# A change to a kernel

A Trainium2 kernel in raw Bass. Each change is traced through the code before it is run; then its result is given, and at the end why.

## The inputs

From the reference program:

~~~python
D_MODEL = 2048
BATCH = 1
SEQ = 256
DEPTH = 1
PLE_DIM = 256
ATTN_HEADS = 8
ATTN_HEAD_DIM = 128
ATTN_WIDTH = ATTN_HEADS * ATTN_HEAD_DIM
MOBA_BLOCK = 256
MOBA_TOPK = 3
MOBA_Q_BLOCK = 128
REL_BUCKETS = 32
REL_MAX_DISTANCE = 128
SSM_D_INNER = D_MODEL
SSM_HEAD_DIM = 64
SSM_HEADS = SSM_D_INNER // SSM_HEAD_DIM
SSM_GROUPS = 4
SSM_STATE = 128
SSM_CONV = 4
SSM_CHUNK = 256
SSM_CONV_DIM = SSM_D_INNER + 2 * SSM_GROUPS * SSM_STATE
SC_WIDTH = D_MODEL // 2
SC_CONV = 3
N_BRANCHES = 3
D_FF = 4 * D_MODEL
IN_PROJ_WIDTH = 3 * ATTN_WIDTH + SSM_D_INNER + SSM_CONV_DIM + SSM_HEADS + 3 * SC_WIDTH + N_BRANCHES * D_MODEL
NORM_EPS = 1e-6
NEG_INF = -1e30
kernel_name = "hybrid_moba_ssd_shortconv_trunk"
_drawn_inputs = setup_inputs
def setup_inputs(seed: int = 0) -> dict:
    key = jax.random.key(seed)
    ks = jax.random.split(key, 32)
    def w(k, fan_in, fan_out):
        return jax.random.normal(k, (DEPTH, fan_in, fan_out), jnp.float32) * fan_in ** -0.5
    def gain(k, width):
        return 1.0 + 0.05 * jax.random.normal(k, (DEPTH, width), jnp.float32)
    u = jax.random.uniform(ks[8], (DEPTH, SSM_HEADS), jnp.float32)
    dt0 = jnp.exp(u * (math.log(0.1) - math.log(0.001)) + math.log(0.001))
    return {
        "x": jax.random.normal(ks[0], (BATCH, SEQ, D_MODEL), jnp.float32),
        "p": jax.random.normal(ks[1], (DEPTH, BATCH, SEQ, PLE_DIM), jnp.float32),
        "rel_bias": 0.5 * jax.random.normal(ks[2], (REL_BUCKETS, ATTN_HEADS), jnp.float32),
        "g_mix_pre": gain(ks[3], D_MODEL),
        "w_in": w(ks[4], D_MODEL, IN_PROJ_WIDTH),
        "ssm_conv_w": jax.random.normal(ks[5], (DEPTH, SSM_CONV, SSM_CONV_DIM), jnp.float32) * SSM_CONV ** -0.5,
        "ssm_conv_b": 0.01 * jax.random.normal(ks[6], (DEPTH, SSM_CONV_DIM), jnp.float32),
        "ssm_dt_bias": dt0 + jnp.log(-jnp.expm1(-dt0)),
        "ssm_a_log": jnp.log(jax.random.uniform(ks[9], (DEPTH, SSM_HEADS), jnp.float32, 1.0, 16.0)),
        "ssm_d": 1.0 + 0.1 * jax.random.normal(ks[10], (DEPTH, SSM_HEADS), jnp.float32),
        "ssm_norm_g": gain(ks[11], SSM_D_INNER),
        "sc_conv_w": jax.random.normal(ks[12], (DEPTH, SC_CONV, SC_WIDTH), jnp.float32) * SC_CONV ** -0.5,
        "w_br_attn": w(ks[13], ATTN_WIDTH, D_MODEL),
        "w_br_ssm": w(ks[14], SSM_D_INNER, D_MODEL),
        "w_br_conv": w(ks[15], SC_WIDTH, D_MODEL),
        "w_out": w(ks[16], D_MODEL, D_MODEL),
        "g_mix_post": gain(ks[17], D_MODEL),
        "g_mlp_pre": gain(ks[18], D_MODEL),
        "w_mlp_up": w(ks[19], D_MODEL, D_FF),
        "w_mlp_down": w(ks[20], D_FF, D_MODEL),
        "g_mlp_post": gain(ks[21], D_MODEL),
        "g_ple_pre": gain(ks[22], D_MODEL),
        "w_ple_gate": w(ks[23], D_MODEL, D_MODEL),
        "w_ple_proj": w(ks[24], PLE_DIM, D_MODEL),
        "g_ple_post": gain(ks[25], D_MODEL),
    }
def setup_inputs(seed=0):
    import zlib
    import numpy as np
    out = dict(_drawn_inputs(seed))
    spreads = {}
    factors = {'ssm_conv_b': 8.0, 'g_ple_pre': 5.77}
    for name, (base, spread) in spreads.items():
        noise = np.random.default_rng([zlib.crc32(name.encode()), seed]).standard_normal(out[name].shape)
        drawn = base * np.exp(spread * noise) if base else spread * noise
        out[name] = __import__('jax').numpy.asarray(drawn.astype(out[name].dtype))
    for name, factor in factors.items():
        out[name] = (out[name] * factor).astype(out[name].dtype)
    return out
~~~

## The kernel

This version passes the check below. Parts that the changes do not touch are left out, as marked.

~~~python
from contextlib import ExitStack
import numpy as np
import concourse.bass as bass
from concourse import mybir
F32 = mybir.dt.float32
F32R = mybir.dt.float32r
ALU = mybir.AluOpType
ACT = mybir.ActivationFunctionType
AX = mybir.AxisListType
ds = bass.ds
P = 128
T = 256
D = 2048
DT = D // P
# ... lines 15 to 23 left out
STAGES = [
# ... lines 25 to 32 left out
    ("gm", 56, 4),
# ... lines 34 to 41 left out
UNIT0, BLOCK0 = {}, {}
_u = _b = 0
for _name, _units, _blocks in STAGES:
    UNIT0[_name], BLOCK0[_name] = _u, _b
# ... lines 46 to 60 left out
def build(nc, wstream, x_in, x_tok_in, p_in, consts_in, heads_in, rel_in, gains_in, dt_in, out):
# ... lines 62 to 64 left out
    def place(name, shape, dt=F32, where=None):
        size = 4 * int(np.prod(shape[1:]))
        if where is None:
            where = at[0]
            at[0] += (size + 31) // 32 * 32
        return nc.alloc_sbuf_tensor_at(name, shape, dt, offset=where)
    def region(kib):
        where = at[0]
# ... lines 73 to 79 left out
    x_tok = place("x_tok", [P, 2, D], where=x_region)
    act1 = place("act1", [P, DT, 2, T], F32R)
    w1 = region(16)
    merged = place("merged", [P, 2, D], where=w1)
    y = place("y", [P, 2, D], where=w1)
# ... lines 85 to 97 left out
    gain_mix = place("gain_mix", [P, D], where=w2)
    w3 = region(48)
    y_att = place("y_att", [P, 8, 2, T], F32R, where=w3)
    act0 = place("act0", [P, DT, 2, T], F32R, where=w3 + 16384)
    conv = place("conv", [P, 32, T], where=w3 + 16384)
    bc = place("bc", [P, 8, T], where=w3 + 16384)
    cb = place("cb", [P, GROUPS, CAUSAL], where=w3)
    a_rows = place("a_rows", [P, GROUP_HEADS, T], where=w3 + 6144)
    dtv = place("dt", [SSM_HEADS, T], where=w3 + 14336)
    a_cum = place("a_cum", [SSM_HEADS, T], where=w3 + 15360)
    t0 = w3 + 16384 + 8192
    decay = [place("decay0", [P, 4, CAUSAL], where=t0), place("decay1", [P, 4, CAUSAL], where=w2 + 24576)]
    xs = place("xs", [P, 4, T], where=t0 + 6144)
    z = place("z", [P, 4, T], where=t0 + 10240)
    xdt = place("xdt", [P, 2, 512], where=t0 + 14336)
    mask = place("mask", [P, CAUSAL], where=t0 + 18432)
    dt_tok = place("dt_tok", [P, 2, SSM_HEADS], where=t0 + 19968)
    a_tok = place("a_tok", [P, 2, SSM_HEADS], where=t0 + 20224)
    s_abs = place("s_abs", [SSM_HEADS, T], where=t0)
    s_exp = place("s_exp", [SSM_HEADS, T], where=t0 + 1024)
    s_log = place("s_log", [SSM_HEADS, T], where=t0 + 2048)
    s_dif = place("s_dif", [SSM_HEADS, T], where=t0 + 3072)
    s_one = place("s_one", [SSM_HEADS, T], where=t0 + 4096)
    s_a = place("s_a", [SSM_HEADS, T], where=t0 + 5120)
    ah = place("ah", [SSM_HEADS, 1], where=t0 + 20480)
    act3 = place("act3", [P, DT, 2, T], F32R, where=w3)
    emb = place("emb", [P, 2, D], where=w3 + 32768)
# ... lines 125 to 130 stand in the diff
    right = place("right", [P, 2, 2, T], where=block_region)
    rowbuf = place("rowbuf", [P, 2, 512], where=block_region)
    ev = place("ev", [P, 2, 2, T])
    squares_region = region(4)
    group_sq = place("group_sq", [P, 4, T], where=squares_region)
    squares = place("squares", [P, 2, 512], where=squares_region)
    dt_w = place("dt_w", [P, DT, SSM_HEADS], where=squares_region)
    dt_wg = place("dt_wg", [P, DT, SSM_HEADS], where=squares_region + 2048)
    dt_parts = place("dt_parts", [P, T], where=squares_region)
    pT = place("p_T", [P, 2, T])
    p_act = place("p_act", [P, 2, 2, T], F32R)
    rg = place("rg", [P, T])
    dt_raw = place("dt_raw", [SSM_HEADS, T])
    rs = place("rs", [P, T])
    ident = place("ident", [P, P])
    ones = place("ones", [P, P])
    consts = place("consts", [P, CONSTS])
    head_consts = place("head_consts", [SSM_HEADS, 2])
# ... lines 149 to 159 left out
    with ctx:
        def sem(name):
            return ctx.enter_context(nc.semaphore(name))
# ... lines 163 to 166 left out
        hi_ready, lo_ready, unit_done = sem("hi_ready"), sem("lo_ready"), sem("unit_done")
        right_copied, block_done = sem("right_copied"), sem("block_done")
# ... lines 169 to 177 left out
        bias_filled, bias_stored, bias_loaded = sem("bias_filled"), sem("bias_stored"), sem("bias_loaded")
        x_squared, x_sq_added, x_summed = sem("x_squared"), sem("x_sq_added"), sem("x_summed")
        var_ready, std_ready, rs_ready = sem("var_ready"), sem("std_ready"), sem("rs_ready")
        normed, normed_hi, normed_lo = sem("normed"), sem("normed_hi"), sem("normed_lo")
        x_tok_loaded, mix_gain_loaded, gains_loaded = (
            sem("x_tok_loaded"), sem("mix_gain_loaded"), sem("gains_loaded"))
        post_squared, post_gained, post_added, post_var, post_std, post_inverse = (
            sem("post_squared"), sem("post_gained"), sem("post_added"), sem("post_var"), sem("post_std"),
            sem("post_inverse"))
        pre_squared, pre_added, pre_var, pre_std, pre_inverse = (
            sem("pre_squared"), sem("pre_added"), sem("pre_var"), sem("pre_std"), sem("pre_inverse"))
        x_new, turned, turned_hi, turned_lo = sem("x_new"), sem("turned"), sem("turned_hi"), sem("turned_lo")
        emb_copied = sem("emb_copied")
        head_staged, scores_done = sem("head_staged"), sem("scores_done")
        logits_ready, negmax_ready, exp_ready = sem("logits_ready"), sem("negmax_ready"), sem("exp_ready")
        denom_inv, probs_ready, probsT_done = sem("denom_inv"), sem("probs_ready"), sem("probsT_done")
        probsT_copied = sem("probsT_copied")
        pv_done, y_att_hi = sem("pv_done"), sem("y_att_hi")
# ... lines 196 to 201 stand in the diff
        a_ready, a_stored, tok_done, tok_copied = sem("a_ready"), sem("a_stored"), sem("tok_done"), sem("tok_copied")
        a_rows_loaded = [sem("a_rows_loaded0"), sem("a_rows_loaded1")]
        seg_ready = [sem("seg_ready0"), sem("seg_ready1")]
        decay_ready = [sem("decay_ready0"), sem("decay_ready1")]
        mix_ready = [sem("mix_ready0"), sem("mix_ready1")]
        xs_taps, xs_ready, xsT_done, xdt_ready = sem("xs_taps"), sem("xs_ready"), sem("xsT_done"), sem("xdt_ready")
        y_done, z_ready, y_skipped, y_gated = sem("y_done"), sem("z_ready"), sem("y_skipped"), sem("y_gated")
        group_squared, group_summed = sem("group_squared"), sem("group_summed")
        squares_added = sem("squares_added")
        group_var, group_std_ready, group_rs = sem("group_var"), sem("group_std_ready"), sem("group_rs")
        y_normed, y_ssm_hi, y_ssm_lo = sem("y_normed"), sem("y_ssm_hi"), sem("y_ssm_lo")
        p_hi, p_split = sem("p_hi"), sem("p_split")
        up_summed, hidden_hi = sem("up_summed"), sem("hidden_hi")
        ple_gate, emb_scaled, ple_gated, ple_squared, ple_gained = (
            sem("ple_gate"), sem("emb_scaled"), sem("ple_gated"), sem("ple_squared"), sem("ple_gained"))
        tile_done = sem("tile_done")
        ple_added, ple_var, ple_std, ple_inverse = (
            sem("ple_added"), sem("ple_var"), sem("ple_std"), sem("ple_inverse"))
        out_ready, out_stored = sem("out_ready"), sem("out_stored")
        block = ctx.enter_context(nc.Block())
        def two(tensor, i):
            return tensor[:, ds(2 * i, 2)]
        BRANCHES = 8
        NORM_AT = (10, 12, 14, 15)
        UNCOPIED = BRANCHES + 1
        UP_COPIES = BLOCK0["gm"] - UNCOPIED
        gate = ev.rearrange("p a b t -> p (a b t)").rearrange("p (k n) -> p k n", k=2)
        def m_bank(j, odd):
            return bank[4 + j % 2 * 2 + odd].rearrange("p (a t) -> p a t", a=2)
        NEXT = ("mlp", "ple")
        def turned_tile(kt):
            return bank[4 + kt // 4 % 2 * 2 + kt % 2][:, kt // 2 % 2 * T:kt // 2 % 2 * T + T]
        OUT_PARTS = ((0, 0, 1024), (0, 1024, 1024), (1, 0, 1024), (1, 1024, 512), (1, 1536, 512))
        @block.sync
        def _(sp):
            def load_x(i):
                sp.dma_start(xT[:, 4 * i:4 * i + 4, :], x_in[:, 4 * i:4 * i + 4, :]).then_inc(x_loaded[i], 16)
            def load_w(n):
                sp.dma_start(raw[:, n, :], wstream[n]).then_inc(w_loaded[n], 16)
            sp.dma_start(consts[:, 0:DT], consts_in[:, 0:DT]).then_inc(gain_loaded, 16)
# ... lines 242 to 267 left out
        def _(act):
            def split_hi(e, c):
# ... lines 270 to 273 left out
                act.activation(whi[:, s, :], raw[:, s, :], ACT.Copy).then_inc(hi_ready, 1)
# ... lines 275 to 278 left out
            def copy_right(ue, uc, be, bc_):
                g = bc_ % 2
                act.wait_ge(unit_done, ue + (uc + 1))
                if bc_ >= 2 or not isinstance(be, int):
                    act.wait_ge(block_done, be + (bc_ - 1))
                act.activation(right[:, g], pair[g][:, :, T:2 * T], ACT.Copy).then_inc(right_copied, 1)
            def split_normed(j):
                for b in (2 * j, 2 * j + 1):
                    act.wait_ge(normed, b + 1)
                    act.activation(act1[:, 2 * b:2 * b + 2, 0, :], ev[:, b % 2], ACT.Copy)\
                       .then_inc(normed_hi, 1)
            def split_x(first, end):
                for kt in range(first, end):
                    act.activation(act0[:, kt, 0, :], xT[:, kt, :], ACT.Copy,
# ... lines 293 to 296 left out
            def copy_v(b):
# ... lines 298 to 300 left out
                for t in range(2):
                    i = act.activation(v_tok[:, t, 512 * b:512 * b + 512], pair[b][:, t, :], ACT.Copy,
                                       scale=rs_col[:, t:t + 1])
                i.then_inc(v_copied, 1)
            def sigmoid_gate(ue, uc, de, done):
                act.wait_ge(unit_done, ue + (uc + 1))
                act.wait_ge(block_done, de + done)
# ... lines 308 to 315 left out
            act.activation(whi[:, 0, 0:512], raw[:, 0, 0:512], ACT.Copy).then_inc(first_hi, 1)
            act.activation(whi[:, 0, 512:1024], raw[:, 0, 512:1024], ACT.Copy).then_inc(hi_ready, 1)
# ... lines 318 to 341 left out
            U, B = UNIT0["qk"], BLOCK0["qk"]
# ... lines 343 to 353 left out
            U, B = UNIT0["att"], BLOCK0["att"]
            with act.Fori(0, 8) as h:
                for c in range(8):
# ... lines 357 to 363 left out
                    if c == 6:
                        act.wait_ge(pv_done, h + 1)
                        act.activation(y_att[:, ds(h, 1), 0, :], bank[7][:, 0:T], ACT.Copy)\
# ... lines 367 to 369 left out
            for name in ("ga", "gc"):
                U, B = UNIT0[name], BLOCK0[name]
                with act.Fori(0, 4) as it:
                    for c in range(12):
# ... lines 374 to 376 left out
                        if c == 7 and name == "ga":
                            act.wait_ge(sc_gated, it + 1)
                            act.activation(y_sc[:, ds(it * 2, 2), 0, :], conv[:, ds(it * 2 + 8, 2), :],
                                           ACT.Copy).then_inc(sc_hi, 1)
            U, B = UNIT0["xs"], BLOCK0["xs"]
# ... lines 382 to 394 left out
            U, B = UNIT0["ssd"], BLOCK0["ssd"]
# ... lines 396 to 412 left out
            def group_hi(g):
                act.wait_ge(y_normed, g + 1)
                act.activation(act2[:, ds(g * 4, 4), 0, :], z[:, :, :], ACT.Copy).then_inc(y_ssm_hi, 1)
            def group(g, first=False, last=False):
                for c in range(16):
# ... lines 418 to 430 left out
                            act.wait_ge(y_done, g * 2 + 1)
                        segments(g + 1, 0, c - 13)
                    if c == 4 and not first:
                        group_hi(g - 1)
                    if c % 4 == 3 and not (last and c > 8):
                        copy_right(g * 16, U + c, g * 4, B + c // 4)
                    if c == 6:
                        act.wait_ge(xs_taps, g * 4 + 4)
                        act.activation(xs[:, :, :], xs[:, :, :], ACT.Silu).then_inc(xs_ready, 1)
                    if c == 12:
                        act.wait_ge(block_done, g * 4 + (B + 2))
                        act.activation(z[:, :, :], z[:, :, :], ACT.Silu).then_inc(z_ready, 1)
                    if c == 15:
                        act.wait_ge(y_gated, g + 1)
                        act.activation(group_sq[:, :, :], z[:, :, :], ACT.Square).then_inc(group_squared, 1)
            group(0, first=True)
            with act.Fori(1, GROUPS - 1) as g:
                group(g)
# ... lines 449 to 458 stand in the diff
                if c == 1:
# ... lines 460 to 467 stand in the diff
            act.activation(p_act[:, :, 0, :], pT[:, :, :], ACT.Copy).then_inc(p_hi, 1)
            act.activation(scrap[:, 0:1], ones[:, 0:1], ACT.Sqrt)
            def post_squares(k, b, src):
                if b:
                    act.wait_ge(post_squared, 8 * k + 2 * b)
                elif k:
                    act.wait_ge(pre_squared, 4)
                for t in range(2):
                    act.activation(squares[:, t, :], src[:, t, :], ACT.Square,
                                   accum_out=post_parts[:, t, b:b + 1]).then_inc(post_squared, 1)
            def pre_squares(k, j):
                act.wait_ge(x_new, 4 * k + j + 1)
                if j:
                    act.wait_ge(pre_squared, 4 * k + j)
                else:
                    act.wait_ge(post_squared, 8 * k + 8)
                for t in range(2):
                    i = act.activation(squares[:, t, :], x_tok[:, t, 512 * j:512 * j + 512], ACT.Square,
                                       accum_out=pre_parts[:, t, j:j + 1])
                i.then_inc(pre_squared, 1)
            def turned_split(k, j, gain):
                for kt in range(4 * j, 4 * j + 4):
# ... lines 490 to 493 left out
                    act.activation(act1[:, kt, 0, :], turned_tile(kt), ACT.Copy,
                                   scale=consts[:, gain + kt:gain + kt + 1]).then_inc(turned_hi, 1)
            def emb_copy(i):
                act.wait_ge(unit_done, UNIT0[f"emb{i}"] + 1)
                src = ps[:, 6:8, :] if i % 2 else pair[BLOCK0[NEXT[i // 2]] % 2]
                act.activation(emb[:, :, 512 * i:512 * i + 512], src, ACT.Copy).then_inc(emb_copied, 1)
# ... lines 500 to 507 left out
            U, B = UNIT0["out"], BLOCK0["out"]
            for b in range(4):
                for c in range(8):
                    step(0, U + 8 * b + c)
                    if b == 0 and c == 3:
                        split_merged(3)
# ... lines 514 to 516 left out
            def hidden(be, b):
                act.wait_ge(block_done, be + (BLOCK0["mlp"] + b + 1))
                act.activation(act2[:, 2 * b:2 * b + 2, 0, :], ev[:, b % 2], ACT.Copy).then_inc(hidden_hi, 1)
            def quarter(e, be, first=False, last_=False):
                U, B = UNIT0["mlp"], BLOCK0["mlp"]
# ... lines 522 to 536 left out
                for b in range(4):
                    for c in range(8):
                        step(e, U + 32 + 8 * b + c)
                    if last_:
                        act.wait_ge(block_done, be + B + 8 + b + 1)
# ... lines 542 to 547 left out
            U, B = UNIT0["ple"], BLOCK0["ple"]
# ... lines 549 to 598 left out
        def _(dve):
            def split_lo(e, c):
                s = c % SLOTS
                dve.wait_ge(hi_ready, e + (c + 1))
                dve.tensor_tensor(wlo[:, s, :], raw[:, s, :], whi[:, s, :], ALU.subtract)\
# ... lines 604 to 608 left out
            def sum_to(dst, be, bc_, signal, uncopied=0):
                g = bc_ % 2
                dve.wait_ge(right_copied, be + (bc_ + 1 - uncopied))
                dve.tensor_tensor(dst, pair[g][:, :, 0:T], right[:, g], ALU.add).then_inc(signal, 1)
            def column(i):
                return consts[:, ds(i, 1)]
            def norm_x(j):
# ... lines 616 to 624 left out
                for b in (2 * j, 2 * j + 1):
                    dve.wait_ge(normed_hi, b + 1)
                    dve.tensor_tensor(act1[:, 2 * b:2 * b + 2, 1, :], ev[:, b % 2],
                                      act1[:, 2 * b:2 * b + 2, 0, :], ALU.subtract).then_inc(normed_lo, 1)
            def rest_x(first, end):
                for kt in range(first, end):
                    dve.wait_ge(x_hi, kt + 1)
                    dve.scalar_tensor_tensor(act0[:, kt, 1, :], xT[:, kt, :],
                                             consts[:, G_MIX_PRE + kt:G_MIX_PRE + kt + 1], act0[:, kt, 0, :],
                                             ALU.mult, ALU.subtract).then_inc(x_lo, 1)
# ... lines 635 to 644 left out
            dve.tensor_tensor(wlo[:, 0, 0:512], raw[:, 0, 0:512], whi[:, 0, 0:512], ALU.subtract)\
               .then_inc(first_lo, 1)
            dve.wait_ge(hi_ready, 1)
            dve.tensor_tensor(wlo[:, 0, 512:1024], raw[:, 0, 512:1024], whi[:, 0, 512:1024], ALU.subtract)\
# ... lines 649 to 655 left out
            for c in range(16):
# ... lines 657 to 666 left out
                if c == 9:
                    dve.wait_ge(x_summed, 1)
                    dve.tensor_scalar(rs_col[:, :], bank[5][:, 0:2], 1.0 / D, EPS, ALU.mult, ALU.add)\
                       .then_inc(col_var, 1)
                    dve.tensor_scalar(rs[:, :], bank[4][:, 0:T], 1.0 / D, EPS, ALU.mult, ALU.add)\
# ... lines 672 to 680 left out
            U, B = UNIT0["qk"], BLOCK0["qk"]
            dve.wait_ge(normed_lo, 8)
            for c in range(8):
                step(0, U + c)
                if c % 4 == 3:
                    sum_to(qk[:, 2 * (c // 4):2 * (c // 4) + 2], 0, B + c // 4, block_done)
# ... lines 687 to 690 left out
            with dve.Fori(1, 4) as it:
                for c in range(8):
                    step(it * 8, U + c)
                    if c % 4 == 3:
                        sum_to(qk[:, ds(it * 4 + 2 * (c // 4), 2), :], it * 2, B + c // 4, block_done)
            dve.wait_ge(consts_loaded, 16)
            U, B = UNIT0["att"], BLOCK0["att"]
# ... lines 698 to 700 left out
            with dve.Fori(0, 8) as h:
                for c in range(8):
# ... lines 703 to 725 left out
                    if c == 6:
                        dve.wait_ge(y_att_hi, h + 1)
                        dve.tensor_tensor(y_att[:, ds(h, 1), 1, :], bank[7][:, 0:T],
                                          y_att[:, ds(h, 1), 0, :], ALU.subtract)
                    if c % 4 == 3:
                        sum_to(conv[:, ds(h * 4 + 2 * (c // 4), 2), :], h * 2, B + c // 4, block_done)
            dve.wait_ge(dt_summed, 1)
            dve.wait_ge(heads_loaded, 16)
            dve.tensor_scalar(dt_raw[:, :], bank[5][0:SSM_HEADS, 0:T], head_consts[:, 0:1], None, ALU.add)\
               .then_inc(block_done, 1)
            def gate_branch(ue, uc, ge, gates, n, first):
                dve.wait_ge(unit_done, ue + (uc + 1))
                dve.wait_ge(gate_ready, ge + gates)
                if first:
                    dve.tensor_tensor(merged[:, :, n], pair[0], gate, ALU.mult).then_inc(block_done, 1)
# ... lines 741 to 743 left out
                dve.tensor_tensor(merged[:, :, n], merged[:, :, n], rowbuf[:, :, :], ALU.add)\
                   .then_inc(block_done, 1)
            def sc_step(it, c):
                ch = conv[:, ds(it * 2, 2), :]
                y = conv[:, ds(it * 2 + 8, 2), :]
                def tap(k, shift):
                    for t in range(2):
                        w = column(it * 6 + (SC_W + 3 * t + k))
                        src = conv[:, ds(it * 2 + t, 1), 0:T - shift]
                        dst = conv[:, ds(it * 2 + (8 + t), 1), shift:T]
                        if shift == 0:
                            i = dve.tensor_scalar(dst, src, w, None, ALU.mult)
                        else:
                            i = dve.scalar_tensor_tensor(dst, src, w, dst, ALU.mult, ALU.add)
# ... lines 758 to 772 left out
                if c == 8:
                    dve.wait_ge(sc_hi, it + 1)
                    dve.tensor_tensor(y_sc[:, ds(it * 2, 2), 1, :], y, y_sc[:, ds(it * 2, 2), 0, :],
                                      ALU.subtract)
            def conv4(src, dst, tile, k, signal):
                shift = 3 - k
                w, b = column(tile * 4 + (CONV_W + k)), column(tile + CONV_B)
                if shift == 0:
                    i = dve.tensor_scalar(dst(0, T), src(0, T), w, b, ALU.mult, ALU.add)
                else:
                    i = dve.scalar_tensor_tensor(dst(shift, T), src(0, T - shift), w, dst(shift, T),
# ... lines 784 to 796 left out
            for i, (name, side) in enumerate((("ga", sc_step), ("gc", bc_step))):
                U, B = UNIT0[name], BLOCK0[name]
# ... lines 799 to 804 left out
            U, B = UNIT0["xs"], BLOCK0["xs"]
            for c in range(8):
# ... lines 807 to 847 left out
                if c % 4 == 3:
                    sum_to(ev[:, c // 4], 0, B + c // 4, block_done, UNCOPIED)
            U, B = UNIT0["ssd"], BLOCK0["ssd"]
# ... lines 851 to 879 left out
            def group_lo(g):
                dve.wait_ge(y_ssm_hi, g + 1)
                dve.tensor_tensor(act2[:, ds(g * 4, 4), 1, :], z[:, :, :], act2[:, ds(g * 4, 4), 0, :],
                                  ALU.subtract).then_inc(y_ssm_lo, 1)
            def group(g, first=False, last=False):
                for c in range(16):
# ... lines 886 to 888 left out
                    if c == 0:
                        dve.wait_ge(block_done, g * 4 + B)
# ... lines 891 to 899 left out
                    if c == 4:
# ... lines 901 to 907 left out
                        sum_to(z[:, 0:2, :], g * 4, B, block_done, UNCOPIED)
# ... lines 909 to 913 left out
                    if c == 7:
                        dve.wait_ge(lo_ready, g * 16 + (U + c + 1 + LEAD))
                        sum_to(z[:, 2:4, :], g * 4, B + 1, block_done, UNCOPIED)
# ... lines 917 to 922 left out
                                dt_tok[:, k, ds(g * 8, 8)].unsqueeze(2).to_broadcast([P, 8, HEAD_DIM]),
                                ALU.mult)
                        ins.then_inc(xdt_ready, 1)
                    if c in (11, 15) and not last:
                        sum_to(ev[:, c // 4 - 2], g * 4, B + c // 4, block_done, UNCOPIED)
                    if c == 14:
                        dve.wait_ge(y_done, g * 2 + 2)
                        for t in range(4):
                            ins = dve.scalar_tensor_tensor(
                                xs[:, t, :], xs[:, t, :], column(g * 4 + (D_SKIP + t)),
                                bank[6 + t // 2][:, t % 2 * T:t % 2 * T + T], ALU.mult, ALU.add)
                        ins.then_inc(y_skipped, 1)
                        dve.wait_ge(y_skipped, g + 1)
                        dve.wait_ge(z_ready, g + 1)
                        dve.tensor_tensor(z[:, :, :], xs[:, :, :], z[:, :, :], ALU.mult).then_inc(y_gated, 1)
            group(0, first=True)
            with dve.Fori(1, GROUPS - 1) as g:
                group(g)
# ... lines 941 to 950 stand in the diff
                step(0, U + c)
                if c == 1:
                    group_variance(GROUPS - 1)
                if c == 2:
# ... lines 955 to 962 stand in the diff
            dve.wait_ge(p_hi, 1)
            dve.tensor_tensor(p_act[:, :, 1, :], pT[:, :, :], p_act[:, :, 0, :], ALU.subtract).then_inc(p_split, 1)
            def post_sums(k):
                dve.wait_ge(post_squared, 8 * k + 8)
                dve.tensor_reduce(post_rs[:, :], post_parts[:, :, :], AX.X, ALU.add).then_inc(post_added, 1)
                dve.wait_ge(post_added, k + 1)
                dve.tensor_scalar(post_rs[:, :], post_rs[:, :], 1.0 / D, EPS, ALU.mult, ALU.add)\
                   .then_inc(post_var, 1)
            def post_root(k):
                dve.wait_ge(post_std, k + 1)
                dve.reciprocal(post_rs[:, :], post_rs[:, :]).then_inc(post_inverse, 1)
                dve.wait_ge(post_inverse, k + 1)
                if k == 0:
                    dve.wait_ge(block_done, BLOCK0["mlp"])
                else:
                    dve.wait_ge(post_gained, 4)
            def new_x(k, j):
                n = slice(512 * j, 512 * j + 512)
# ... lines 981 to 985 left out
            def turned_rest(k, j, gain):
                for kt in range(4 * j, 4 * j + 4):
                    dve.wait_ge(turned_hi, 16 * k + kt + 1)
                    dve.scalar_tensor_tensor(act1[:, kt, 1, :], turned_tile(kt),
                                             consts[:, gain + kt:gain + kt + 1], act1[:, kt, 0, :],
                                             ALU.mult, ALU.subtract).then_inc(turned_lo, 1)
# ... lines 992 to 1012 left out
            def pre_chain(k):
# ... lines 1014 to 1016 left out
                dve.tensor_scalar(pre_rs[:, :], pre_rs[:, :], 1.0 / D, EPS, ALU.mult, ALU.add).then_inc(pre_var, 1)
            U, B = UNIT0["out"], BLOCK0["out"]
            dve.wait_ge(x_tok_loaded, 16 * 4)
            for b in range(4):
                n = slice(512 * b, 512 * b + 512)
                for c in range(8):
                    step(0, U + 8 * b + c)
                    if b == 0 and c == 3:
                        merged_rest(3)
# ... lines 1026 to 1032 left out
                i.then_inc(block_done, 1)
            turn(0, G_MLP_PRE)
            def hidden(be, qe, b):
                g = (BLOCK0["mlp"] + b) % 2
# ... lines 1037 to 1039 left out
                dve.scalar_tensor_tensor(ev[:, b % 2], ev[:, b % 2], 0.0, ev[:, b % 2], ALU.max, ALU.mult)\
                   .then_inc(block_done, 1)
                dve.wait_ge(hidden_hi, qe + (b + 1))
                dve.tensor_tensor(act2[:, 2 * b:2 * b + 2, 1, :], ev[:, b % 2],
                                  act2[:, 2 * b:2 * b + 2, 0, :], ALU.subtract)
            def down_sums(e, b, first):
                n = slice(512 * b, 512 * b + 512)
                src = pair[(BLOCK0["mlp"] + b) % 2]
# ... lines 1048 to 1054 left out
                i.then_inc(block_done, 1)
            def post_gain(b, dst):
                n = slice(512 * b, 512 * b + 512)
                dve.wait_ge(block_done, BLOCK0["ple"] - 3 + b)
                dve.tensor_tensor(dst, y[:, :, n], gain_mlp[:, n].unsqueeze(1).to_broadcast([P, 2, 512]), ALU.mult)\
# ... lines 1060 to 1096 left out
            U, B = UNIT0["ple"], BLOCK0["ple"]
            def gated(b):
                n = slice(512 * b, 512 * b + 512)
# ... lines 1100 to 1119 left out
            n = slice(1536, 2048)
            dve.wait_ge(ple_squared, 6)
            dve.wait_ge(emb_scaled, 4)
            for t in range(2):
# ... lines 1124 to 1130 left out
                dve.tensor_scalar(ple_rs[:, t:t + 1], ple_rs[:, t:t + 1], 1.0 / D, EPS, ALU.mult, ALU.add)\
# ... lines 1132 to 1136 left out
                for k, n0, w in OUT_PARTS:
                    if k == t:
                        at_ = slice(n0, n0 + w)
# ... lines 1140 to 1142 left out
        def _(pool):
# ... lines 1144 to 1174 left out
            for h in range(HEADS):
                pool.wait_ge(unit_done, 32 + h)
                shifted = bass.AP(tensor=bias_rows.ap().tensor, offset=h * P * CAUSAL + P - 1,
                                  ap=[[CAUSAL - 1, P], [1, T]])
                pool.dma_start(bias[:, h, :], shifted).then_inc(bias_loaded, 16)
            pool.wait_ge(block_done, BLOCK0["att"])
# ... lines 1181 to 1188 left out
            for i in range(4):
                pool.wait_ge(normed, 8)
                pool.wait_ge(unit_done, UNIT0["ga"] + 8 * i)
                n = slice(1024 * (i % 2), 1024 * (i % 2) + 1024)
                pool.dma_start(x_tok[:, i // 2, n], x_tok_in[:, i // 2, n]).then_inc(x_tok_loaded, 16)
            pool.wait_ge(block_done, BLOCK0["xs"])
            pool.memset(mask[:, :], 1.0).then_inc(mask_made, 1)
            pool.wait_ge(mask_made, 1)
            for first, n in ((0, T), (T, P)):
                pool.affine_select(out=mask[:, first:first + n], in_=mask[:, first:first + n],
                                   compare_op=ALU.is_ge, fill=0.0, base=0, pattern=[[1, n]],
                                   channel_multiplier=-1).then_inc(mask_made, 1)
            pool.wait_ge(a_ready, 1)
            pool.dma_start(decay_rows.ap(), a_cum[:, :]).then_inc(a_stored, 16)
            pool.wait_ge(a_stored, 16)
            rows = decay_rows.ap()
            def load_rows(first, half):
                pool.dma_start(a_rows[:, 4 * half:4 * half + 4, :],
                               rows[ds(first + 4 * half, 4), :].partition_broadcast(P))\
                    .then_inc(a_rows_loaded[half], 16)
            load_rows(0, 0)
            load_rows(0, 1)
            with pool.Fori(0, GROUPS - 1) as g:
# ... lines 1212 to 1217 stand in the diff
                pool.wait_ge(unit_done, UNIT0["mlp"] + after)
                pool.dma_start(tile[:, :], gains_in[i + 1].partition_broadcast(P)).then_inc(gains_loaded, 16)
            pool.wait_ge(gains_loaded, 32)
            for b in range(4):
                n = slice(512 * b, 512 * b + 512)
                pool.wait_ge(unit_done, UNIT0["mlp"] + 40 if b < 2 else UNIT0["ple"] + 10)
                pool.wait_ge(emb_copied, b + 1)
                for k in range(2):
                    i = pool.tensor_tensor(emb_gain[:, k, n], emb[:, k, n], gain_ple[:, n], ALU.mult)
                i.then_inc(emb_scaled, 1)
        @block.tensor
        def _(pe):
            def products(e, c, act_of, kts, be, bc_, first, last, tiles=2, place=None, split=None):
                s, g = c % SLOTS, bc_ % 2
                place = place or (lambda i, t: i * 256 + t * P)
                if first and (bc_ >= 2 or not isinstance(be, int)):
                    pe.wait_ge(block_done, be + (bc_ - 1))
                for i, kt in enumerate(kts):
# ... lines 1236 to 1247 left out
            def rows_unit(e, c, acts, kt, into, first, last, split=None, raw_x=False, tiles=(0, 1), parts=(0, 1)):
                s = c % SLOTS
                pe.wait_ge(lo_ready, e + (c + 1))
                for i in parts:
# ... lines 1252 to 1255 left out
                    for t in tiles:
# ... lines 1257 to 1259 left out
                        n = slice(512 * i, 512 * i + 512)
# ... lines 1261 to 1267 left out
            def rows_block(e, c, acts, be, bc_):
                pe.wait_ge(block_done, be + (bc_ - 1))
# ... lines 1270 to 1294 left out
            halves = (slice(0, 512), slice(512, 1024))
# ... lines 1296 to 1320 left out
            U, B = UNIT0["qk"], BLOCK0["qk"]
# ... lines 1322 to 1336 left out
            U, B = UNIT0["att"], BLOCK0["att"]
# ... lines 1338 to 1367 left out
            pe.wait_ge(block_done, BLOCK0["dt"])
            for i, (name, acts) in enumerate((("ga", y_att), ("gc", y_sc))):
                U, B = UNIT0[name], BLOCK0[name]
                def gated_branch(it):
                    gate_block(it * 12, U, it, 4 * i)
                    pe.wait_ge(block_done, it + B)
# ... lines 1374 to 1379 left out
            U, B = UNIT0["xs"], BLOCK0["xs"]
# ... lines 1381 to 1396 left out
            U, B = UNIT0["ssd"], BLOCK0["ssd"]
# ... lines 1398 to 1402 left out
            def group(g, first=False, last=False):
                for c in range(16):
                    if last and c == 8:
                        pe.wait_ge(block_done, g * 4 + (B + 1))
# ... lines 1407 to 1418 left out
                        mm.then_inc(xsT_done, 1)
                    for half in range(2 if c == 12 else 0):
                        pe.wait_ge(xdt_ready, g + 1)
                        pe.wait_ge(mix_ready[half], g + 1)
                        for i0 in (0, 2):
                            heads = [(4 * half + i, bank[6 + half][HEAD_DIM * (i % 2):HEAD_DIM * (i % 2 + 1),
                                                                  i // 2 * T:i // 2 * T + T], i)
                                     for i in (i0, i0 + 1)]
                            for h, y, i in heads:
                                pe.matmul(y, xdt[:, 0, h * HEAD_DIM:(h + 1) * HEAD_DIM], decay[half][:, i, 0:T],
                                          start=True, stop=False)
                            for h, y, i in heads:
                                mm = pe.matmul(y[:, P:T], xdt[:, 1, h * HEAD_DIM:(h + 1) * HEAD_DIM],
                                               decay[half][:, i, T:CAUSAL], start=False, stop=True)
                        mm.then_inc(y_done, 1)
            group(0, first=True)
            with pe.Fori(1, GROUPS - 1) as g:
                group(g)
# ... lines 1437 to 1444 stand in the diff
                            kt = 4 * j + 2 * a + odd
                            mm = pe.transpose(m_bank(j, odd)[:, a, t * P:t * P + P],
                                              merged[:, t, kt * P:kt * P + P], ident[:, :])
                    mm.then_inc(m_turned, 1)
            U, B = UNIT0["gm"], BLOCK0["gm"]
            for j in range(4):
                pe.wait_ge(block_done, B + j)
                for c in range(8):
                    if j == 0 and c == 6:
                        pe.wait_ge(y_ssm_lo, GROUPS)
                    rows_unit(0, U + 16 * j + c, act2, 2 * c, pair[0], c == 0, c == 7)
                    if j == 0 and c == 1:
                        sum_group(GROUPS - 1)
                if j < 3:
# ... lines 1459 to 1466 stand in the diff
                if b >= 2:
# ... lines 1468 to 1475 stand in the diff
            def turn_chunk(k, j):
                pe.wait_ge(x_new, 4 * k + j + 1)
                if j == 1:
                    pe.wait_ge(emb_copied, 2 * k + 2)
                if j >= 2:
                    pe.wait_ge(turned_lo, 16 * k + 4 * j - 4)
                for odd in range(2):
                    for kt in (4 * j + odd, 4 * j + odd + 2):
                        for t in range(2):
                            mm = pe.transpose(turned_tile(kt)[:, t * P:t * P + P],
                                              x_tok[:, t, kt * P:kt * P + P], ident[:, :])
                    mm.then_inc(turned, 1)
            def turn(k):
                B = BLOCK0[NEXT[k]]
                if k == 0:
                    pe.wait_ge(p_split, 1)
                    pe.wait_ge(post_squared, 6)
                pe.wait_ge(block_done, B - 1)
# ... lines 1494 to 1508 left out
            U, B = UNIT0["mlp"], BLOCK0["mlp"]
# ... lines 1510 to 1527 left out
            U, B = UNIT0["ple"], BLOCK0["ple"]
            for c in range(28):
                if c in (0, 8):
                    pe.wait_ge(block_done, B + c // 8 - 1)
# ... lines 1532 to 1551 left out
def kernel(**inputs):
# ... lines 1553 to 1565 left out
    put(_blocks(w, XBC + D, DTC))
    for g0, branch in ((G, a["w_br_attn"][0]), (G + 2 * D, a["w_br_conv"][0])):
        gates, branches = _rows(w[:, g0:g0 + D]), _rows(branch)
# ... lines 1569 to 1571 left out
    xsb, zb = _blocks(w, XBC, XBC + D), _blocks(w, Z, XBC)
    gates, branches = _rows(w[:, G + D:G + 2 * D]), _rows(a["w_br_ssm"][0])
# ... lines 1574 to 1585 left out
    for q in range(4):
        ups = _blocks(up, D * q, D * (q + 1))
        put(ups if q else _in_turns(ups))
        put(_rows(down[D * q:D * (q + 1)]))
# ... lines 1590 to 1601 left out
    arrays = {
        "w_stream": wstream,
        "x_in": feature_major(a["x"][0]),
        "x_tok_in": a["x"][0].reshape(2, P, D).transpose(1, 0, 2),
# ... lines 1606 to 1616 left out
    out = nc.dram_tensor("out", (P, 2, D), F32, kind="ExternalOutput").ap()
# ... lines 1618 to 1620 left out
    return y.transpose(1, 0, 2).reshape(1, T, D)
~~~

## The check

Each version is built for the chip and then run in the instruction-level simulator with its race detector on. The run must end, and the outputs must be finite and agree with the reference within bounds. A version can fail by a data race, a semaphore race, a deadlock, NaN or inf, wrong values, a read of memory that it has not written, or a refusal by the build. The simulator fills memory that was never written with NaN and refuses most reads of bytes that still belong to an earlier tile.

## Change 1, to the kernel above

~~~diff
--- before.py
+++ after.py
@@ -125,6 +125,12 @@
     gain_mlp = place("gain_mlp", [P, D], where=w3)
     gain_ple = place("gain_ple", [P, D], where=w3 + 8192)
     emb_gain = place("emb_gain", [P, 2, D], where=w3 + 16384)
+    U16 = mybir.dt.uint16
+    planes = place("planes", [P, 2, D // 4], where=w3 + 32768)
+    crossed = place("crossed", [P, 2, D // 4], where=w3 + 32768 + 4096)
+    joined = place("joined", [P, 4, T], where=w3 + 32768 + 8192)
+    planes = planes[:, :, :].bitcast(U16).rearrange("p a (t n) -> p a t n", t=2)
+    crossed = crossed[:, :, :].bitcast(U16).rearrange("p a (k n) -> p a k n", k=4)
     rel = place("rel", [HEADS, BUCKETS], where=w3)
     bias_row = place("bias_row", [HEADS, CAUSAL], where=w3 + 1024)
     block_region = region(4)
@@ -196,6 +202,7 @@
         sc_product, sc_taps, sc_gated, sc_hi = sem("sc_product"), sem("sc_taps"), sem("sc_gated"), sem("sc_hi")
         gate_ready, branch_gated = sem("gate_ready"), sem("branch_gated")
         m_turned, m_hi, m_lo = sem("m_turned"), sem("m_hi"), sem("m_lo")
+        m_planes, m_crossed, m_joined = sem("m_planes"), sem("m_crossed"), sem("m_joined")
         dt_summed, bc_taps, bc_ready, cb_done, cb_masked = (
             sem("dt_summed"), sem("bc_taps"), sem("bc_ready"), sem("cb_done"), sem("cb_masked"))
         soft_dve, soft_act = sem("soft_dve"), sem("soft_act")
@@ -449,10 +456,19 @@
             group(GROUPS - 1, last=True)
             U, B = UNIT0["gm"], BLOCK0["gm"]
             def split_merged(j):
+                if j < 3:
+                    act.wait_ge(m_joined, 2 * j + 2)
+                    act.activation(act3[:, 4 * j:4 * j + 4, 0, :], joined[:, :, :], ACT.Copy).then_inc(m_hi, 1)
+                    return
                 for odd in range(2):
-                    act.wait_ge(m_turned, 2 * j + odd + 1)
-                    act.activation(act3[:, 4 * j + odd:4 * j + odd + 3:2, 0, :], m_bank(j, odd), ACT.Copy)\
-                       .then_inc(m_hi, 1)
+                    act.wait_ge(m_turned, odd + 1)
+                    act.activation(act3[:, 12 + odd:15 + odd:2, 0, :], m_bank(3, odd), ACT.Copy).then_inc(m_hi, 1)
+            def cross_merged(j):
+                act.wait_ge(m_planes, 2 * j + 2)
+                for a in range(2):
+                    for t in range(2):
+                        act.dma_start_transpose(crossed[:, a, :, t * P:t * P + P], planes[:, a, t, :])\
+                           .then_inc(m_crossed, 16)
             sigmoid_gate(0, U - 1, 0, B)
             for c in range(56):
                 step(0, U + c)
@@ -460,8 +476,10 @@
                     group_std(GROUPS - 1)
                 if c == 3:
                     group_hi(GROUPS - 1)
-                if c % 16 == 12:
-                    split_merged(c // 16)
+                if c % 16 == 10 and c < 48:
+                    cross_merged(c // 16)
+                if c % 16 == 2 and c > 2:
+                    split_merged(c // 16 - 1)
                 if c % 16 == 0 and c:
                     sigmoid_gate(0, U + c - 1, 0, B + c // 16)
             act.wait_ge(p_loaded, 16)
@@ -941,10 +959,16 @@
             group(GROUPS - 1, last=True)
             U, B = UNIT0["gm"], BLOCK0["gm"]
             def merged_rest(j):
+                if j < 3:
+                    dve.wait_ge(m_hi, j + 1)
+                    dst = act3[:, 4 * j:4 * j + 4]
+                    dve.tensor_tensor(dst[:, :, 1, :], joined[:, :, :], dst[:, :, 0, :], ALU.subtract)\
+                       .then_inc(m_lo, 1)
+                    return
                 for odd in range(2):
-                    dve.wait_ge(m_hi, 2 * j + odd + 1)
-                    dst = act3[:, 4 * j + odd:4 * j + odd + 3:2]
-                    dve.tensor_tensor(dst[:, :, 1, :], m_bank(j, odd), dst[:, :, 0, :], ALU.subtract)\
+                    dve.wait_ge(m_hi, 3 + odd + 1)
+                    dst = act3[:, 12 + odd:15 + odd:2]
+                    dve.tensor_tensor(dst[:, :, 1, :], m_bank(3, odd), dst[:, :, 0, :], ALU.subtract)\
                        .then_inc(m_lo, 1)
             group_squares(GROUPS - 1)
             for c in range(56):
@@ -955,8 +979,8 @@
                     group_norm(GROUPS - 1)
                 if c == 3:
                     group_lo(GROUPS - 1)
-                if c % 16 == 12:
-                    merged_rest(c // 16)
+                if c % 16 == 3 and c > 3:
+                    merged_rest(c // 16 - 1)
                 if c % 16 == 7:
                     j = c // 16
                     gate_branch(0, U + c, 0, BRANCHES + j + 1, slice(512 * j, 512 * j + 512), first=False)
@@ -1212,6 +1236,18 @@
                 for half in range(2):
                     pool.wait_ge(seg_ready[half], g * 4 + 4)
                     load_rows(g * 8 + 8, half)
+            for j in range(3):
+                n = slice(512 * j, 512 * j + 512)
+                pool.wait_ge(block_done, BLOCK0["gm"] + j + 1)
+                halves_of = merged[:, :, n].bitcast(U16).rearrange("p t (n k) -> p t n k", k=2)
+                for a in range(2):
+                    pool.tensor_copy(planes[:, a], halves_of[:, :, :, a]).then_inc(m_planes, 1)
+                if j:
+                    pool.wait_ge(m_lo, j)
+                pool.wait_ge(m_crossed, 64 * (j + 1))
+                words = joined[:, :, :].bitcast(U16).rearrange("p k (n a) -> p k n a", a=2)
+                for a in range(2):
+                    pool.tensor_copy(words[:, :, :, a], crossed[:, a]).then_inc(m_joined, 1)
             pool.wait_ge(unit_done, UNIT0["out"])
             pool.dma_start(gain_mix[:, :], gains_in[0].partition_broadcast(P)).then_inc(mix_gain_loaded, 16)
             for i, (tile, after) in enumerate(((gain_mlp, 16), (gain_ple, 24))):
@@ -1437,8 +1473,6 @@
             group(GROUPS - 1, last=True)
             def turn_merged(j):
                 pe.wait_ge(block_done, BLOCK0["gm"] + j + 1)
-                if j >= 2:
-                    pe.wait_ge(m_lo, 2 * j - 2)
                 for odd in range(2):
                     for a in range(2):
                         for t in range(2):
@@ -1459,8 +1493,6 @@
                     pe.wait_ge(gate_ready, BRANCHES + j + 1)
                     for c in range(8):
                         rows_unit(0, U + 16 * j + 8 + c, act1, 2 * c, pair[1], c == 0, c == 7)
-                        if c == 3:
-                            turn_merged(j)
             pe.wait_ge(gate_ready, BRANCHES + 4)
             U, B = UNIT0["out"], BLOCK0["out"]
             for b in range(4):
@@ -1468,8 +1500,8 @@
                     pe.wait_ge(post_squared, 2 * b - 2)
                 pe.wait_ge(block_done, B + b - 1)
                 for j in range(8):
-                    if b == 0 and j % 2 == 0:
-                        pe.wait_ge(m_lo, j + 2)
+                    if b == 0 and j in (0, 2, 4, 6):
+                        pe.wait_ge(m_lo, j // 2 + 1 if j < 6 else 5)
                     rows_unit(0, U + 8 * b + j, act3, 2 * j, pair[(B + b) % 2], j == 0, j == 7)
                     if b == 0 and j == 2:
                         turn_merged(3)
~~~

### Trace

1. The hunks, in order.
- Names: `planes` (w3+32768, 4096 B), `crossed` (w3+36864, 4096 B) and `joined` (w3+40960, 4096 B). The first two are rebound as U16 views.
- Semaphores `m_planes`, `m_crossed`, `m_joined`.
- ACT: `split_merged(j<3)` reads `joined`. `split_merged(3)` waits `m_turned` 1 and 2 on banks 6 and 7. New `cross_merged` issues four DMA transposes.
- ACT schedule: cross at c=10, 26, 42; split at c=18, 34, 50.
- DVE: `merged_rest(j<3)` makes one `m_lo` increment each, at c=19, 35, 51. `merged_rest(3)` waits `m_hi` 4 and 5.
- Pool: loop over j=0..2 splitting `merged` into halves and joining them again.
- PE: the `m_lo` wait in `turn_merged` and its three calls in gm are gone. The out waits become 1, 2, 3, 5.

2. Space and shapes. w3 has 49152 B. `joined` ends at offset 45056, so nothing grows. `planes` is [P,2,512] F32, as U16 [P,2,1024], split to [P,2,2,512]. `crossed` becomes [P,2,4,256]. `merged[:, :, n]` is [P,2,512] F32, as U16 [P,2,1024], then [P,2,512,2]; index a gives [P,2,512], equal to `planes[:, a]`. `joined` as U16 is [P,4,512], then [P,4,256,2]; index a gives [P,4,256], equal to `crossed[:, a]`. All shapes match.

3. Does Pool touch anything illegal? Both sides of its copies are SBUF, so its lack of a PSUM path does not matter. A uint16 value is at most 65535, exact below 2^24 even if the copy passes through fp32. The bit patterns survive, including halves that would look like NaN in a float format.

4. Is the transpose legal? It is issued from ACT (HWDGE), writes SBUF, has 2-byte elements, 128 partitions, and destination starts at multiples of 256 B from an aligned base. These meet the Trainium skill's DMA transpose constraints (DMA: Bandwidth & Descriptors). That list names bf16 and fp16 beside "2-byte"; uint16 has the same width, and the Trainium skill does not say that it is refused. Input is [128,512] and output [128,4,128]; the natural blocked result is out[p,k,q] = in[q,128k+p]. The builder's handling of the 3-D output is not visible, which leaves a small build risk.

5. Is the layout the old one? Old: kt = 4j+2a+odd took `merged[:, t, kt*P...]` into columns t*P. New: k holds features 512j+128k+p, hence kt=4j+k, and tokens sit at t*P+q. `act3[:, 4j:4j+4, 0, :]` receives exactly that. Half a=0 goes to half 0 of each word, and a=1 to half 1. The values are the same.

6. Who still owns the aliased bytes? Offsets from w3: xs 30720..34816, z 34816..38912, xdt 38912..43008, mask 43008..44544, dt_tok 44544..44800, a_tok 44800..45056. So `planes` lies on xs and z, `crossed` on z and xdt, and `joined` on xdt, mask, dt_tok and a_tok. Could Pool overwrite z while group 3 still needs it? Pool waits `block_done >= BLOCK0["gm"]+1`, which DVE raises in `gate_branch` at c=7. DVE ran `group_norm(3)` at c=2 and `group_lo(3)` at c=3, the latter after `y_ssm_hi >= 4`, so ACT's last z read is finished. DVE is strict FIFO, so its own z read is earlier than that increment.

7. The same for xdt, xs and a_tok. PE's last xdt read carries `y_done`, awaited by DVE at c=14 of group 3, before gm. The xs skip sum is behind `y_skipped`. ACT's decay work feeds the matmuls that `y_done` covers. mask, dt_tok and a_tok are under `joined`, written later still. `ah` starts at 45056, just past it. The aliasing closes.

8. First trip, j=0. DVE c=7 gives gm+1. Pool makes two copies, `m_planes`=2. ACT at c=10 waits for 2 and issues four transposes, 64 on `m_crossed`. Pool waits for 64, makes two copies, `m_joined`=2. ACT at c=18 waits for 2 and raises `m_hi` to 1. DVE at c=19 waits for 1 and raises `m_lo` to 1.
Four DMAs share `m_crossed`. The Trainium skill warns that an intermediate count does not tell which data landed; the wait here is for the full 64 of all those issued, so it is sound.

9. Middle trip, j=1. Pool waits for gm+2 (DVE c=23). `planes` is rewritten after `m_crossed >= 64`, so the old transposes have finished reading it. ACT's new transposes write `crossed` after `m_planes >= 4`. Those increments follow Pool's reads of `crossed` from j=0. Do consecutive Pool instructions fail as a barrier here? Each core runs its own share in order, and the increment needs all eight cores, so every core has finished the earlier reads. `joined` is rewritten after `m_lo >= 1`; DVE raised that after its read and after `m_hi >= 1`, so ACT's read is done too. Does Pool read partitions that another core just wrote? `merged` comes from DVE and `crossed` from DMA, so no.

10. Last trip, j=2. Pool waits for gm+3 (DVE c=39), `m_lo >= 2` (DVE c=35) and `m_crossed >= 192`. ACT c=50 waits for `m_joined` 6; DVE c=51 waits for `m_hi` 3, giving `m_lo`=3. Could 128 be met with part of a later batch? A later batch starts only after Pool has passed the previous wait.

11. Deadlock? ACT stalled at c=10 has already run step 10, while DVE needs only c=7 and PE unit 7, whose operands come from earlier splits. ACT at c=18 needs only Pool and DMAs. DVE at c=19 needs ACT at c=18. ACT's gate at c=16 awaits PE unit 15, which needs no merged work now. The c=34/35 and c=50/51 pairs repeat this. Pool's `unit_done >= UNIT0["out"]` wait follows the loop and delays only the gain loads. The insides of `step` are left out, but ACT leads DVE at each stall by the printed indices.

12. The tail. `turn_merged(3)` waits for gm+4 and makes `m_turned` 1, 2; ACT waits for 1, 2 and makes `m_hi` 4, 5; DVE waits for 4, 5 and makes `m_lo` 4, 5. PE in out: units 0–1 read kt 0..3 with `m_lo` 1; units 2–3 kt 4..7 with 2; units 4–5 kt 8..11 with 3; units 6–7 kt 12..15 with 5. `turn_merged(3)` is issued after unit 2, before the wait for 5, so no cycle exists.

13. Removed wait `m_lo >= 2*j-2`. It guarded banks 6 and 7 against j=1's readers. With j=1 gone, the last visible reader of those banks is DVE's skip sum in ssd, ordered before gm+4 by DVE's own queue. Later turns into banks 4..7 follow PE's wait for `m_lo >= 5`. No bank conflict appears.

14. Other reuse. `y` shares bytes with `merged`: Pool's reads reach DVE through `m_planes`, the transposes, `m_joined` and `m_hi` before the out stage. `emb` covers all three new buffers; `emb_copy` waits for an emb unit, and `turn_chunk` ties emb0 and emb1 to the turn that follows out. The emb unit order is left out, but that placement puts it after PE's wait for `m_lo` 5. The act3 slices w3..24576 overlay `cb`, `a_rows` and `bc`; they are now written later than before, and `m_joined` still descends from DVE's wait on PE's gm units, later than every ssd matmul.

15. Crossbar exclusivity: every transpose printed comes from ACT, one stream, and ordinary SP or Pool DMAs beside it need nothing.

16. Weighing. No race, miscount or cycle was found. The riskiest new access is Pool's write of `planes` over xs and z, closed by `pool.wait_ge(block_done, BLOCK0["gm"] + j + 1)` after `group_lo(3)`. What remains is the builder's acceptance of the uint16 transpose with a 3-D output. The forecast is a pass.

Verdict before the run: it passes the check (chance of passing: 77 in 100).

### Result

The version passed the check. It also gave the right result on a Trainium2 chip.

## Why change 1 passed

A near version failed with a data race:

~~~text
RaceCondition: Single-core race (core 0)
WRITE(emb_94) without proper synchronization with prior op READ(p16_126) that updates tr_sem to 17, but this WRITE only waited on tr_sem >= 1. The prior op is SDMA packets on HWDGE queue of Activation (qActDynamicHW) engines 0,1,2,3,4,5,6,7,8,9,10,11,12,13,14,15 (#2 on engine 0).
Prior Instruction I-1227 : ACT DmaTransposeAnt wait:S[tr_sem]>=1 out=[dt.uint16@t16_127_set:[[512, 128], [128, 4], [1, 128]]] in=[dt.uint16@p16_126_set:[[512, 128], [1, 512]]] tile_src_rows=16 tile_src_cols=128  update:S[tr_sem]+=16
[cut]
~~~

From that version to this one (the hunks that bear on the fault; 4 others are left out):

~~~diff
--- before.py
+++ after.py
@@ -126,4 +126,10 @@
     gain_ple = place("gain_ple", [P, D], where=w3 + 8192)
     emb_gain = place("emb_gain", [P, 2, D], where=w3 + 16384)
+    U16 = mybir.dt.uint16
+    planes = place("planes", [P, 2, D // 4], where=w3 + 32768)
+    crossed = place("crossed", [P, 2, D // 4], where=w3 + 32768 + 4096)
+    joined = place("joined", [P, 4, T], where=w3 + 32768 + 8192)
+    planes = planes[:, :, :].bitcast(U16).rearrange("p a (t n) -> p a t n", t=2)
+    crossed = crossed[:, :, :].bitcast(U16).rearrange("p a (k n) -> p a k n", k=4)
     rel = place("rel", [HEADS, BUCKETS], where=w3)
     bias_row = place("bias_row", [HEADS, CAUSAL], where=w3 + 1024)
@@ -219,7 +226,4 @@
             sem("ple_added"), sem("ple_var"), sem("ple_std"), sem("ple_inverse"))
         out_ready, out_stored = sem("out_ready"), sem("out_stored")
-        tr_sem = sem("tr_sem")
-        p16 = nc.alloc_sbuf_tensor_at("p16", [P, 512], mybir.dt.uint16, offset=w3 + 32768 + 12288)
-        t16 = nc.alloc_sbuf_tensor_at("t16", [P, 4, 128], mybir.dt.uint16, offset=w3 + 32768 + 14336)
         block = ctx.enter_context(nc.Block())
         def two(tensor, i):
@@ -453,20 +457,28 @@
             U, B = UNIT0["gm"], BLOCK0["gm"]
             def split_merged(j):
+                if j < 3:
+                    act.wait_ge(m_joined, 2 * j + 2)
+                    act.activation(act3[:, 4 * j:4 * j + 4, 0, :], joined[:, :, :], ACT.Copy).then_inc(m_hi, 1)
+                    return
                 for odd in range(2):
-                    act.wait_ge(m_turned, 2 * j + odd + 1)
-                    act.activation(act3[:, 4 * j + odd:4 * j + odd + 3:2, 0, :], m_bank(j, odd), ACT.Copy)\
-                       .then_inc(m_hi, 1)
+                    act.wait_ge(m_turned, odd + 1)
+                    act.activation(act3[:, 12 + odd:15 + odd:2, 0, :], m_bank(3, odd), ACT.Copy).then_inc(m_hi, 1)
+            def cross_merged(j):
+                act.wait_ge(m_planes, 2 * j + 2)
+                for a in range(2):
+                    for t in range(2):
+                        act.dma_start_transpose(crossed[:, a, :, t * P:t * P + P], planes[:, a, t, :])\
+                           .then_inc(m_crossed, 16)
             sigmoid_gate(0, U - 1, 0, B)
             for c in range(56):
                 step(0, U + c)
-                if c == 10:
-                    act.wait_ge(tr_sem, 1)
-                    act.dma_start_transpose(t16[:, :, :], p16[:, :]).then_inc(tr_sem, 16)
                 if c == 1:
                     group_std(GROUPS - 1)
                 if c == 3:
                     group_hi(GROUPS - 1)
-                if c % 16 == 12:
-                    split_merged(c // 16)
+                if c % 16 == 10 and c < 48:
+                    cross_merged(c // 16)
+                if c % 16 == 2 and c > 2:
+                    split_merged(c // 16 - 1)
                 if c % 16 == 0 and c:
                     sigmoid_gate(0, U + c - 1, 0, B + c // 16)
@@ -948,8 +960,14 @@
             U, B = UNIT0["gm"], BLOCK0["gm"]
             def merged_rest(j):
+                if j < 3:
+                    dve.wait_ge(m_hi, j + 1)
+                    dst = act3[:, 4 * j:4 * j + 4]
+                    dve.tensor_tensor(dst[:, :, 1, :], joined[:, :, :], dst[:, :, 0, :], ALU.subtract)\
+                       .then_inc(m_lo, 1)
+                    return
                 for odd in range(2):
-                    dve.wait_ge(m_hi, 2 * j + odd + 1)
-                    dst = act3[:, 4 * j + odd:4 * j + odd + 3:2]
-                    dve.tensor_tensor(dst[:, :, 1, :], m_bank(j, odd), dst[:, :, 0, :], ALU.subtract)\
+                    dve.wait_ge(m_hi, 3 + odd + 1)
+                    dst = act3[:, 12 + odd:15 + odd:2]
+                    dve.tensor_tensor(dst[:, :, 1, :], m_bank(3, odd), dst[:, :, 0, :], ALU.subtract)\
                        .then_inc(m_lo, 1)
             group_squares(GROUPS - 1)
@@ -1219,6 +1237,16 @@
                     pool.wait_ge(seg_ready[half], g * 4 + 4)
                     load_rows(g * 8 + 8, half)
-            pool.wait_ge(block_done, BLOCK0["gm"] + 1)
-            pool.tensor_copy(p16[:, :], merged[:, 0, 0:512].bitcast(mybir.dt.uint16).rearrange("p (n k) -> p n k", k=2)[:, :, 0]).then_inc(tr_sem, 1)
+            for j in range(3):
+                n = slice(512 * j, 512 * j + 512)
+                pool.wait_ge(block_done, BLOCK0["gm"] + j + 1)
+                halves_of = merged[:, :, n].bitcast(U16).rearrange("p t (n k) -> p t n k", k=2)
+                for a in range(2):
+                    pool.tensor_copy(planes[:, a], halves_of[:, :, :, a]).then_inc(m_planes, 1)
+                if j:
+                    pool.wait_ge(m_lo, j)
+                pool.wait_ge(m_crossed, 64 * (j + 1))
+                words = joined[:, :, :].bitcast(U16).rearrange("p k (n a) -> p k n a", a=2)
+                for a in range(2):
+                    pool.tensor_copy(words[:, :, :, a], crossed[:, a]).then_inc(m_joined, 1)
             pool.wait_ge(unit_done, UNIT0["out"])
             pool.dma_start(gain_mix[:, :], gains_in[0].partition_broadcast(P)).then_inc(mix_gain_loaded, 16)
@@ -1477,6 +1501,6 @@
                 pe.wait_ge(block_done, B + b - 1)
                 for j in range(8):
-                    if b == 0 and j % 2 == 0:
-                        pe.wait_ge(m_lo, j + 2)
+                    if b == 0 and j in (0, 2, 4, 6):
+                        pe.wait_ge(m_lo, j // 2 + 1 if j < 6 else 5)
                     rows_unit(0, U + 8 * b + j, act3, 2 * j, pair[(B + b) % 2], j == 0, j == 7)
                     if b == 0 and j == 2:
~~~

The three new buffers share bytes with `emb`, which starts at `w3 + 32768` and is 16384 B long. `planes`, `crossed` and `joined` take its first 12288 B. A DMA transpose still reading `planes` when ACT writes `emb` would race.

The near version did this. `p16` lay at `w3 + 32768 + 12288`, inside `emb`, and its transpose raised `tr_sem` from 1 to 17. Only the `>= 1` wait existed, so the message reports `WRITE(emb_94)` against the DMA's `READ(p16_126)`. Both were issued from ACT, but issue order does not finish a DMA. The Trainium skill (DMA: Bandwidth & Descriptors) gives only the full completion count as proof.

Here `pool.wait_ge(m_crossed, 64 * (j + 1))` waits for all four transposes of each trip (64, 128, 192). Pool then raises `m_joined`. ACT waits for 2, 4, 6 and raises `m_hi`, DVE raises `m_lo`, and PE waits for 1, 2, 3, 5 in the out stage. ACT's own wait for 6 stands in the gm loop, and `emb_copy` is defined only after that loop, so each of ACT's `emb` writes comes after a wait that implies `m_crossed >= 192`. DVE's last read of `joined` needs more: `emb_copy` waits on a PE unit that likely follows PE's `m_lo` waits, though the emb unit order is left out.

The older tenants are also clear. `pool.wait_ge(block_done, BLOCK0["gm"] + j + 1)` waits for an increment that follows `group_lo(3)` on DVE's queue, so `z` and `xs` are dead before `planes` is written.

The trace in hindsight. The forecast was right. Steps 8 to 10 decided it, since every `m_crossed` wait equals all transposes issued (64, 128, 192), and step 14 carried that order on to `emb`. 

Step 4's doubt, whether the builder takes a uint16 transpose with a 3-D output, is settled: it built and gave the right result on a chip. Step 14 placed the emb units on left-out lines; ACT's own `m_joined` waits already order the transposes and Pool's reads before `emb`. Step 13 relied on the last visible reader of banks 6 and 7, with the bodies of `sum_group` and the group norm left out. Step 7 assumed who reads `mask` and `a_tok`, and step 11 assumed the inside of `step`. The pass agrees with all four in the simulator.

To carry over. When a change adds DMA transposes whose source or destination shares bytes with a later tile, check that some engine waits for the full sum of their increments, and that the later writer, even on the issuing engine, comes after that wait.
